# A change to a kernel

A Trainium2 kernel in raw Bass. Each change is traced through the code before it is run; then its result is given, and at the end why.

## The inputs

From the reference program:

~~~python
D_MODEL = 1024
BATCH = 1
SEQ = 256
DEPTH = 2
CHUNK = 64
Q_BLOCK = 128
MEM_LEN = 256
GMLP_BLOCK = 128
A_GROUPS = 4
A_CH = 128
A_WIDTH = A_GROUPS * A_CH
B_HEADS = 4
B_HEAD_DIM = 128
B_WIDTH = B_HEADS * B_HEAD_DIM
C_HEADS = 4
C_QK_DIM = 64
C_V_DIM = 2 * C_QK_DIM
C_WIDTH = C_HEADS * C_V_DIM
D_GROUPS = 8
D_WIDTH = 512
CONV_W = 3
EVEN_IN = 2 * A_WIDTH + 3 * B_WIDTH + B_HEADS
ODD_IN = 2 * (2 * C_HEADS * C_QK_DIM) + C_WIDTH + 3 * D_WIDTH
EVEN_MIX = A_WIDTH + B_WIDTH
ODD_MIX = C_WIDTH + D_WIDTH
M_HEADS = 4
M_HEAD_DIM = D_MODEL // M_HEADS
D_FF = 2816
N_EXPERTS = 8
TOP_K = 2
D_FF_EXPERT = 3584
REL_BUCKETS = 32
REL_MAX_DIST = 128
EPS = 1e-6
N_EVEN = (DEPTH + 1) // 2
N_ODD = DEPTH // 2
HEAD_DIM = 128
RET_HEADS = D_MODEL // (2 * HEAD_DIM)
RET_DK = HEAD_DIM
RET_DV = HEAD_DIM
HGRN_HEADS = D_MODEL // (2 * HEAD_DIM)
HGRN_DK = HEAD_DIM
HGRN_DV = HEAD_DIM
RET_WIDTH = RET_HEADS * RET_DV
HGRN_WIDTH = HGRN_HEADS * HGRN_DV
RET_QK_W = RET_HEADS * RET_DK
def setup_inputs(seed=0):
    out = dict(first_inputs(seed))
    for name, value in second_inputs(seed + 1).items():
        if name != "x":
            out[name + "_2"] = value
    return out
def setup_inputs(seed=0):
    import zlib
    import numpy as np
    out = dict(_drawn_inputs(seed))
    spreads = {}
    factors = {'norm_mem_q': 3.057,
     'norm_mem_kv': 3.335,
     'diff_lambda_q1': 5.048,
     'ret_norm_w_2': 8.0,
     'hgrn_norm_w_2': 8.0,
     'hgrn_lb_logits_2': 8.0,
     'norm1_w_2': 5.809,
     'norm2_w_2': 6.62,
     'ada_b_2': 3.301,
     'conv_b_2': 34.26,
     'final_norm_w_2': 7.366}
    for name, (base, spread) in spreads.items():
        noise = np.random.default_rng([zlib.crc32(name.encode()), seed]).standard_normal(out[name].shape)
        drawn = base * np.exp(spread * noise) if base else spread * noise
        out[name] = __import__('jax').numpy.asarray(drawn.astype(out[name].dtype))
    for name, factor in factors.items():
        out[name] = (out[name] * factor).astype(out[name].dtype)
    return out
~~~

## The kernel

This version passes the check below. Parts that the changes do not touch are left out, as marked.

~~~python
from contextlib import ExitStack
import math
import numpy as np
import concourse.bass as bass
from concourse import mybir
ACT = mybir.ActivationFunctionType
ALU = mybir.AluOpType
F32 = mybir.dt.float32
F32R = mybir.dt.float32r
I32 = mybir.dt.int32
AX = mybir.AxisListType
P = 128
D = 1024
KB = D // P
S = 256
# ... lines 16 to 27 left out
MSLOT = NSLOT + 1
# ... lines 29 to 87 left out
    before = len(units)
# ... lines 89 to 146 left out
class Groups:
    def __init__(self, full, free):
        self.full, self.free = full, free
# ... lines 150 to 158 left out
    def bank(self, key, i=0):
        return self.at[key, i][0]
    def wait_free(self, eng, key, i=0):
        b, n = self.at[key, i]
        if n:
            eng.wait_ge(self.free[b], n)
    def wait_full(self, eng, key, i=0):
        b, n = self.at[key, i]
        eng.wait_ge(self.full[b], n + 1)
    def wait_drained(self, eng, key, i=0):
        b, n = self.at[key, i]
        eng.wait_ge(self.free[b], n + 1)
    def filled(self, ins, key, i=0):
        ins.then_inc(self.full[self.at[key, i][0]], 1)
    def drained(self, ins, key, i=0):
        ins.then_inc(self.free[self.at[key, i][0]], 1)
def build(nc, w, out):
    ctx = ExitStack()
    with ctx:
# ... lines 178 to 200 left out
        cnt_i = sb("cnt_i", [P, 1], I32)
        line = sb("line", [H, SPAN])
        bank = [ctx.enter_context(nc.psum_tensor(f"bank{i}", [P, 512], F32)) for i in range(8)]
# ... lines 204 to 213 left out
        ident, ones, eps = cst("ident"), cst("ones"), cst("eps")
# ... lines 215 to 233 left out
        lg, selr, comb, pos = (tny(16).rearrange("p (t e) -> p t e", t=2) for _ in range(4))
        cntf = tny(8)
        top = tny(2)
        den = tny(2)
        early_root = tny(1)
        both = tny(16).rearrange("p (kb i) -> p kb i", i=2)
# ... lines 240 to 243 left out
        G = Groups(psum_full, psum_free)
        w_full = [sem(f"w_full{i}") for i in range(MSLOT)]
# ... lines 246 to 267 left out
        sems = {k: sem("s_" + k) for k in PER}
        ABSENT = {"sq": (7,), "sqa": (7, 8), "rc": (7,), "xn": (7,)}
        def W(eng, name, inst, k=1):
            inst -= sum(i < inst for i in ABSENT.get(name, ()))
            eng.wait_ge(sems[name], PER[name] * inst + k)
        SPLIT = {k: i for i, k in enumerate(("f", "f.out", "m0.q", "m0.out", "ffn0", "o", "o.out", "m1.q", "m1.out", "b0",
# ... lines 274 to 287 left out
        M1, M2 = moe_sems(1), moe_sems(2)
# ... lines 289 to 296 left out
        loaded, before_moe, load_no = [0] * MSLOT, [0] * MSLOT, []
        for i in range(len(units)):
            if i == U_MOE:
                before_moe = list(loaded)
# ... lines 301 to 305 left out
        quarters, first_quarter, release, wu_count = [], {}, [], 0
# ... lines 307 to 387 left out
        hm = zs(0, 2).rearrange("p (t d) -> p t d", t=2)
        xg = fm(zs(4, 2), KB)
# ... lines 390 to 433 left out
        def wait_unit(eng, i):
            eng.wait_ge(w_full[slot_of(i)], 32 * load_no[i])
# ... lines 436 to 441 left out
        def wait_src(eng, i, kb):
# ... lines 443 to 451 left out
            elif i == 8:
                eng.wait_ge(M1["scd"], 4 * (NE - 1) + kb // 2 + 2)
        @block.sync
        def _(sp):
# ... lines 456 to 462 left out
            sp.dma_start(ring[slot_of(0)][:, 2048:4096], w["stream"][0, :, 2048:4096]).then_inc(w_full[slot_of(0)], 16)
            sp.sem_inc(w_full[slot_of(0)], 16)
            sp.dma_start(const[:, NFIRST:], w["const"][:, NFIRST:]).then_inc(const_late_in, 16)
            def load(i):
# ... lines 467 to 469 left out
                elif i >= U_MOE:
                    sp.wait_ge(M1["used"], 4 * ((NE - 1) * NU + 2 * MSLOT + i - U_MOE + 1))
                half = 1024 if nm.endswith(".d") and j == FB // 4 else 2048
                for k in range(2):
                    a = slice(half * k, half * (k + 1))
                    sp.dma_start(ring[slot_of(i)][:, a], w["stream"][i, :, a]).then_inc(w_full[slot_of(i)], 16)
            def expert_unit(e, j, full):
                s = moe_slot[j % MSLOT]
                for k in range(2):
                    a = slice(2048 * k, 2048 * (k + 1))
                    sp.dma_start(ring[s][:, a], w["experts"][bass.ds(e, 1), j, :, a].rearrange(
                        "o p c -> (o p) c")).then_inc(full[s], 16)
            def rest_of_expert(it, e, m, full):
                for j in range(MSLOT, 21):
                    sp.wait_ge(m["used"], (it * NU + j - MSLOT + 1) * 4)
                    sp.sem_inc(slot_cleared, 1)
                    expert_unit(e, j, full)
            def experts(it0, m, full, first):
                for j in range(MSLOT):
                    first(j)
                    expert_unit(0, j, full)
                with sp.Fori(0, NE - 1) as e:
                    rest_of_expert(e + it0, e, m, full)
                    for j in range(MSLOT):
                        sp.wait_ge(m["used"], ((e + it0) * NU + NU - MSLOT + j + 1) * 4)
                        sp.sem_inc(slot_cleared, 1)
                        expert_unit(e + 1, j, full)
                rest_of_expert(it0 + NE - 1, NE - 1, m, full)
# ... lines 498 to 508 left out
            experts(0, M1, w_full, lambda j: wait_slot_used(sp, U_MOE - NSLOT + j) if j < NSLOT
                    else wait_quarter_used(sp, Q_MOE - 1))
            G.wait_drained(sp, "rp")
            sp.dma_start(swap[:, :], w["late"]).then_inc(swap_in, 16)
            most = sp.value_load(cnt_i[0:1, 0:1])
            with sp.If(most > CAP):
                sp.wait_ge(M1["used"], 4 * NU * NE)
# ... lines 516 to 533 left out
        def _(pe):
# ... lines 535 to 577 left out
            def proj_f(nm, j, key, x_hi=xh, x_lo=xl, have=(ready, ready), order=range(KB), between=None, paired=False):
                if paired:
# ... lines 580 to 582 left out
                    done = two_blocks([bank[G.bank(key, 4 * j + m)][:, 0:S] for m in range(2)], ws, x_hi, x_lo, *have)
                    for m in range(2):
                        G.filled(done[m], key, 4 * j + m)
                for m in range(2 if paired else 0, 4):
# ... lines 587 to 591 left out
                    have_hi, have_lo = have if m == 0 else (ready, ready)
                    G.filled(block_products(bank[G.bank(key, i)][:, 0:S], hi, lo, x_hi, x_lo, have_hi, have_lo, order),
                             key, i)
            def proj_in_two(nm, key, have, order, between):
                have_hi, have_lo = have
                for half in range(2):
                    for m in range(4):
# ... lines 599 to 613 left out
                        if half:
                            G.filled(mm, key, m)
            def proj_t(nm, j, x_hi=xh, x_lo=xl, between=None):
                for q in range(4):
# ... lines 618 to 620 left out
                    for k in range(2):
                        kb = 2 * q + k
                        c = slice(k * 512, (k + 1) * 512)
                        for t in range(NT):
# ... lines 625 to 629 left out
                            if kb == KB - 1:
                                G.filled(mm, nm, 2 * j + t)
                    used(mm, nm, j, q)
            def keep_busy(key, n):
                for _ in range(n):
                    pe.matmul(bank[G.bank(key)][:, 0:S], ident, const[:, 0:S], start=True, stop=True)
            def norm_sums(i):
                key, first = f"nrm{i}", KB - direct(i)
                G.wait_free(pe, key)
                if i in EXPOSED:
                    keep_busy(key, 2)
# ... lines 641 to 647 left out
                G.filled(mm, key)
            def norm_spread(i):
                key = f"spread{i}"
                G.wait_free(pe, key)
                if i in EXPOSED:
                    keep_busy(key, 1)
                W(pe, "rc", i)
                for t in range(NT):
                    mm = pe.matmul(bank[G.bank(key)][:, t * P:(t + 1) * P], rcol[:, i % 2, t:t + 1].to_broadcast([P, P]),
                                   ident, start=True, stop=True)
                G.filled(mm, key)
                if i in EXPOSED:
                    G.wait_drained(pe, f"nrm{i}")
                    keep_busy(f"nrm{i}", 2)
# ... lines 662 to 664 left out
            def head_norm_sums(i, sq):
# ... lines 666 to 673 left out
                G.filled(mm, key)
            def head_norm_spread(i):
                W(pe, "hrc", i)
                for g in range(2):
                    key = f"hb{i}"
                    G.wait_free(pe, key, g)
                    for n in range(4):
                        mm = pe.matmul(bank[G.bank(key, g)][:, n * P:(n + 1) * P],
                                       hcol[:, 4 * g + n:4 * g + n + 1].to_broadcast([P, P]), ident, start=True, stop=True)
                    G.filled(mm, key, g)
            def transposes(i, h):
# ... lines 685 to 687 left out
                for kt in range(2):
                    for t in range(2):
                        mm = pe.transpose(bank[G.bank(key, h)][:, kt * S + t * P:kt * S + (t + 1) * P],
                                          Pb[:, h, t, kt * P:(kt + 1) * P], ident)
                G.filled(mm, key, h)
            def pv(i, h, v):
# ... lines 694 to 699 left out
                G.filled(mm, key, h)
            def ffn(i, ni, inst):
                norm(ni)
                have_hi, have_lo = split_ready(inst)
                for j in range(FB // 2):
                    key = f"ffn{i}.gu{j}"
                    for f in range(2):
                        if j == 0 and f == 0:
# ... lines 708 to 712 left out
                            G.filled(done[1], key, 0)
# ... lines 714 to 720 left out
                        G.filled(mm, key, f)
# ... lines 722 to 740 left out
                for d in range(KB):
                    for q in range(2):
                        mm = out_products(d, FB - 2 + q, *last[q])
                    if d % 2:
                        G.filled(mm, key, d // 2)
            pe.wait_ge(const_in, 16)
            norm(0)
            proj_f("f.q", 0, "f.q", have=split_ready("f"), paired=True)
# ... lines 749 to 753 left out
            G.filled(mm, "f.f")
# ... lines 755 to 759 left out
            G.filled(pe.matmul(bank[G.bank("line")][0:H, 0:SPAN], cols[0:32, COLS["rel"][0]:COLS["rel"][0] + 4],
# ... lines 761 to 764 left out
            for h in range(H):
# ... lines 766 to 774 left out
                G.filled(mm, "f.S", h)
# ... lines 776 to 783 left out
            for g in range(H):
# ... lines 785 to 789 left out
                G.filled(mm, "f.gm", g)
# ... lines 791 to 795 left out
            have = (lambda kb: W(pe, "xh", n, kb + 1),
                    lambda kb: W(pe, "xl", 0, low_base["f.out"] + kb + 1) if kb < 4
                    else G.wait_drained(pe, "f.pv", kb - 4))
            for j in range(2):
                proj_f("f.out", j, "f.res", have=have if j == 0 else (ready, ready))
            def mem_attention(l, ni, smi, pvi):
# ... lines 802 to 807 left out
                for j in range(2):
                    proj_f(f"m{l}.q", j, f"m{l}.q", have=split_ready(f"m{l}.q") if j == 0 else (ready, ready))
                for h in range(H):
# ... lines 811 to 820 left out
                    G.filled(mm, key, h)
# ... lines 822 to 825 left out
                for h in range(H):
# ... lines 827 to 837 left out
                    G.filled(mm, key, h)
                have = (lambda kb: W(pe, "xh", SPLIT[f"m{l}.out"], kb + 1),
                        lambda kb: G.wait_drained(pe, f"m{l}.pv", kb // 2))
                for j in range(2):
                    proj_f(f"m{l}.out", j, f"m{l}.res", have=have if j == 0 else (ready, ready))
# ... lines 843 to 845 left out
            proj_f("o.q", 0, "o.q", have=split_ready("o"), paired=True)
            proj_f("o.k", 0, "o.k")
            pe.wait_ge(tile_in, 16)
            for h in range(H):
                G.wait_free(pe, "o.bm", h)
                G.filled(pe.matmul(bank[G.bank("o.bm", h)][:, 0:S], cst("flip"), tileR[:, h, :],
                                   start=True, stop=True), "o.bm", h)
            def diff_scores(half, key):
                q, k = fm(zs(0)), fm(zs(1))
                for h in range(H):
# ... lines 856 to 862 left out
                    G.filled(mm, key, h)
# ... lines 864 to 875 left out
            proj_in_two("o.out", "o.res", split_ready("o.out"), (4, 5, 6, 7, 0, 1, 2, 3),
                        lambda m: head_norm_sums(0, zs(6)) if m == 1 else head_norm_spread(0) if m == 3 else None)
            proj_f("o.out", 1, "o.res")
            mem_attention(1, 5, 4, 3)
            def router_rows(kb):
                W(pe, "xn", 6, kb + 1)
                for t in range(2):
                    mm = pe.matmul(bank[G.bank("rl")][:, t * NE:(t + 1) * NE], xg[:, kb, t * P:(t + 1) * P],
# ... lines 884 to 903 stand in the diff
            pe.matmul(rp[:, 0:NE], cst("before"), selr[:, 0, :], start=True, stop=True)
            pe.matmul(rp[:, NE:2 * NE], cst("before"), selr[:, 1, :], start=True, stop=False)
# ... lines 906 to 918 stand in the diff
                    if kb % 4 == 3:
                        mm.then_inc(m["gat"], 1)
            def hidden_transposes(it, j, m):
                pe.wait_ge(m["h"], it * NGU + j + 1)
                if j >= 2:
                    pe.wait_ge(m["hlo"], it * NGU + j - 1)
                for k in range(2):
                    mm = pe.transpose(bank[4 + j % 2][:, k * CAP:(k + 1) * CAP], sg[0:CAP, j % 2, k * P:(k + 1) * P],
                                      ident[0:CAP, 0:CAP])
                mm.then_inc(m["ht"], 1)
            def moe(it, m, ahead):
                pe.wait_ge(m["glo"], it * 2 + 2)
                for j in range(NGU):
# ... lines 932 to 941 left out
                    if j == 1:
                        pe.wait_ge(m["scd"], it * 4 + 1)
                        pe.wait_ge(m["selc"], it * 2 + 2)
                        for t in range(2):
                            mm = pe.transpose(bank[6][0:CAP, t * P:(t + 1) * P], selc_t[:, t, :], ident)
# ... lines 947 to 949 left out
                for j in range(7):
# ... lines 951 to 963 left out
                    if j == 3 and ahead:
                        pe.wait_ge(m["hlo"], it * NGU + NGU)
                        gather(it + 1, m)
                pe.wait_ge(m["tev"], it + 1)
                for g in range(4):
                    if g % 2 == 0:
                        pe.wait_ge(m["yev"], it * 2 + g // 2 + 1)
                    if g >= 2:
                        pe.wait_ge(m["scd"], it * 4 + g)
                    for k in range(2):
                        d = 2 * g + k
# ... lines 975 to 981 stand in the diff
            with pe.If(most > CAP):
                pe.wait_ge(M1["scd"], 4 * NE + 1)
                with pe.Fori(0, PASSES - 1) as r:
                    with pe.Fori(0, NE) as e:
                        gather(r * NE + e, M2)
                        moe(r * NE + e, M2, False)
                pe.wait_ge(M2["scd"], 4 * NE * (PASSES - 1) + 1)
            G.wait_free(pe, "nrm8")
# ... lines 990 to 994 left out
            G.filled(mm, "nrm8")
            G.wait_free(pe, "spread8")
            W(pe, "rc", 8)
            for t in range(NT):
                pe.matmul(bank[G.bank("spread8")][:, t * P:(t + 1) * P], root78[:, t:t + 1].to_broadcast([P, P]),
                          ident, start=True, stop=True)
            for t in range(NT):
                mm = pe.matmul(bank[G.bank("spread8")][:, S + t * P:S + (t + 1) * P],
                               quad[:, 2 + t:3 + t].to_broadcast([P, P]), ident, start=True, stop=True)
            G.filled(mm, "spread8")
            pe.wait_ge(swap_in, 16)
            for l in range(2):
# ... lines 1007 to 1009 left out
                proj_f(f"b{l}.hf", 0, f"b{l}.hf", have=split_ready(f"b{l}"), paired=True)
# ... lines 1011 to 1013 left out
                for i in range(4):
# ... lines 1015 to 1018 left out
                    G.filled(pe.matmul(bank[G.bank(f"b{l}.rot", i)][:, :], swp(LATE, "rot"),
# ... lines 1020 to 1023 left out
                for h in range(H):
# ... lines 1025 to 1027 left out
                    G.filled(pe.matmul(bank[G.bank(key, h)][:, S:S + P], rk[:, h, P:S], rq[:, h, P:S],
                                       start=True, stop=True), key, h)
                def level(lv):
# ... lines 1031 to 1039 left out
                    for t in range(2):
# ... lines 1041 to 1044 left out
                        G.filled(mm, key, t)
                def level_x():
                    W(pe, "xx", l, 8)
                    X = fm(zs(9))
                    G.wait_free(pe, f"b{l}.lvx")
                    for h in range(H):
                        mm = pe.matmul(bank[G.bank(f"b{l}.lvx")][:, h * P:(h + 1) * P], X[:, h, 0:P], X[:, h, P:S],
                                       start=True, stop=True)
                    G.filled(mm, f"b{l}.lvx")
                def linear_pv(key, v, sc):
                    for h in range(H):
# ... lines 1056 to 1062 left out
                        if h % 2:
                            G.filled(mm, key, h // 2)
# ... lines 1065 to 1096 left out
        def _(act):
            at = [0]
            def prep(n=1):
                for Q in range(at[0], at[0] + n):
                    nm, j, q = quarters[Q]
# ... lines 1102 to 1105 left out
                    if Q_MOE <= Q < Q_MOE + 4:
                        act.wait_ge(M1["used"], 4 * NU * NE)
# ... lines 1108 to 1126 left out
            def split_x(i, base=None, kbs=range(KB)):
                for kb in kbs:
                    W(act, "xn", i, kb + 1)
                    if base is None:
                        ins = act.activation(XH[:, kb, :], xnb(kb), ACT.Copy)
                    else:
                        ins = act.activation(XH[:, kb, :], xnb(kb), ACT.Identity, bias=modc[:, base + kb:base + kb + 1])
# ... lines 1134 to 1145 left out
            def exps(i, biased, heads=range(H)):
                key, Pb = SM[i]
                for h in heads:
                    W(act, "smax", i, h + 1)
                    for t in range(2):
                        src = Pb[:, h, t, :] if biased else bank[G.bank(key, h)][:, t * S:(t + 1) * S]
                        ins = act.activation(Pb[:, h, t, :], src, ACT.Exp, bias=nmax[:, 2 * h + t:2 * h + t + 1],
# ... lines 1153 to 1185 left out
            link(act, act.activation(f2, f2, ACT.Exp, scale=-1.0), "ac")
# ... lines 1187 to 1215 left out
            act.activation(lbc[:, 0:8], lbc[:, 0:8], ACT.Exp).then_inc(sems["lb2"], 1)
            W(act, "lam1", 0)
            act.activation(lam[:, 2:4], lam[:, 0:2], ACT.Exp).then_inc(sems["lam2"], 1)
# ... lines 1219 to 1246 left out
            def ffn(i, ni, base=None):
# ... lines 1248 to 1254 left out
                split_x(ni, base)
# ... lines 1256 to 1319 left out
            prep(4)
            evac_pT(2)
            G.wait_full(act, "o.gc", 3)
            split_rows(zs(3), 4, lambda b: W(act, "yd", 0, b + 1))
            head_squares("o.pv", zs(6), 1)
            head_root(0)
            split_rows(zs(10), 0, lambda b: W(act, "y", 0, b + 1))
            prep(4)
            G.wait_full(act, "o.pv", 3)
# ... lines 1329 to 1354 stand in the diff
            def moe(it, m, full, base, ahead):
                def turned(j):
                    act.wait_ge(m["ht"], it * NGU + j + 1)
                    act.activation(HE_hi[:, 2 * j * CAP:2 * (j + 1) * CAP],
                                   bank[4 + j % 2][:, 0:2 * CAP], ACT.Copy).then_inc(m["hev"], 1)
                for u in range(NU):
                    if u < NU - 1:
                        high(it, u + 1, m, full, base)
                    elif ahead:
                        high(it + 1, 0, m, full, base)
# ... lines 1365 to 1367 left out
                    if u == 2:
                        act.wait_ge(m["tr"], it + 1)
                        act.activation(selT, bank[6][0:CAP, 0:S], ACT.Copy).then_inc(m["tev"], 1)
                    if 0 < u <= NGU:
                        turned(u - 1)
                    if u == NGU + 3 and ahead:
                        gathered(it + 1, m)
                act.wait_ge(m["used"], (it * NU + NU) * 4)
# ... lines 1376 to 1382 stand in the diff
            with act.If(most > CAP):
                act.wait_ge(M1["scd"], 4 * NE + 1)
                with act.Fori(0, PASSES - 1) as r:
                    with act.Fori(0, NE) as e:
                        gathered(r * NE + e, M2)
                        high(r * NE + e, 0, M2, w_full2, [0] * MSLOT, False)
                        moe(r * NE + e, M2, w_full2, [0] * MSLOT, False)
                act.wait_ge(M2["scd"], 4 * NE * (PASSES - 1) + 1)
            for l in range(2):
# ... lines 1392 to 1408 left out
                act.activation(T10, z, ACT.Exp, scale=-1.0).then_inc(sems["z0"], 1)
                link(act, act.activation(T9, z, ACT.Abs), "ac")
                link(act, act.activation(T9, T9, ACT.Exp, scale=-1.0), "ac")
# ... lines 1412 to 1420 left out
                def level_exp(lv):
                    W(act, "dd", l, lv)
                    act.activation(E, E, ACT.Exp).then_inc(sems["ee"], 1)
# ... lines 1424 to 1456 left out
        def _(dve):
            def dlink(ins):
                link(dve, ins, "dc")
            at = [0]
            waiting = [(l, j, m) for nm, j in units if nm.startswith("ada") for l in [int(nm[3])] for m in range(4)]
            def modulation():
# ... lines 1463 to 1469 left out
                ins = dve.scalar_tensor_tensor(out=prod, in0=prod, scalar=1.0, in1=c_act[:, :], op0=ALU.mult, op1=ALU.mult,
# ... lines 1471 to 1473 left out
            def modulation_done(l):
                W(dve, "adar", l, NADA)
                mods = modc[:, 48 * l:48 * l + 48]
                dlink(dve.tensor_tensor(mods, mods, col("ada_b", 48 * l, 48), ALU.add))
            def low(n=1, rows=True):
                for Q in range(at[0], at[0] + n):
                    nm, j, q = quarters[Q]
# ... lines 1481 to 1485 left out
            def add_squares(i, kbs):
                for kb in kbs:
                    W(dve, "sq", i, kb + 1)
                    ins = dve.tensor_tensor(sqb(i, 0), sqb(i, 0), sqb(i, kb), ALU.add)
# ... lines 1490 to 1493 left out
            def norm_column(i):
                G.wait_drained(dve, f"nrm{i}")
                dve.reciprocal(rcol[:, i % 2, :], rcol[:, i % 2, :]).then_inc(sems["rc"], 1)
# ... lines 1497 to 1510 left out
            def x_low(inst, base=None):
                for kb in range(KB):
                    W(dve, "xh", SPLIT[inst], kb + 1)
                    hi = XH[:, kb, :].bitcast(F32)
                    if base is None:
                        ins = dve.tensor_tensor(xn_r[:, kb, :], xn[:, kb, :], hi, ALU.subtract)
                    else:
                        ins = dve.scalar_tensor_tensor(out=xn_r[:, kb, :], in0=xn[:, kb, :],
                                                       scalar=modc[:, base + kb:base + kb + 1], in1=hi,
                                                       op0=ALU.add, op1=ALU.subtract)
# ... lines 1521 to 1535 left out
            def residual(key, gate=None, blocks=range(8)):
                for m in blocks:
                    G.wait_full(dve, key, m)
                    b = bank[G.bank(key, m)][:, 0:S]
                    if gate is None:
                        ins = dve.tensor_tensor(xT[:, m, :], b, xT[:, m, :], ALU.add)
                    else:
                        ins = dve.scalar_tensor_tensor(out=xT[:, m, :], in0=b, scalar=modc[:, gate + m:gate + m + 1],
                                                       in1=xT[:, m, :], op0=ALU.mult, op1=ALU.add)
                    G.drained(ins, key, m)
            def row_max(i, bias, after=None):
                key, Pb = SM[i]
                for h in range(H):
                    G.wait_full(dve, key, h)
                    src = bank[G.bank(key, h)][:, :].rearrange("p (t k) -> p t k", t=2)
                    if bias is not None:
                        G.drained(dve.tensor_tensor(Pb[:, h, :, :], src, bias(h), ALU.add), key, h)
                        G.wait_drained(dve, key, h)
                        src = Pb[:, h, :, :]
                    dve.tensor_reduce(nmax[:, 2 * h:2 * h + 2], src, AX.X, ALU.max, negate=True)\
# ... lines 1556 to 1558 left out
            def normalise(i, pvi, biased, final=True, heads=range(H)):
                key, Pb = SM[i]
                for h in heads:
                    W(dve, "sexp", i, h + 1)
                    dlink(dve.reciprocal(rinv[:, 2 * h:2 * h + 2], rsum[:, 2 * h:2 * h + 2]))
# ... lines 1564 to 1584 left out
            dve.tensor_scalar(f1, bank[G.bank("f.f")][0:H, 0:S], cols[0:H, COLS["fox_b"][0]:COLS["fox_b"][0] + 1],
                              None, ALU.add).then_inc(sems["fa"], 1)
# ... lines 1587 to 1590 left out
            dve.tensor_tensor_scan(f2, cst("ones")[0:H, 0:1].to_broadcast([H, S]), f1, 0.0, ALU.mult, ALU.add)\
# ... lines 1592 to 1606 left out
            dve.tensor_reduce(vss, zs(9).rearrange("p (g c) -> p g c", g=8), AX.X, ALU.add)\
# ... lines 1608 to 1611 left out
            dlink(dve.reciprocal(rinv, vss))
# ... lines 1613 to 1619 left out
            for g in range(H):
# ... lines 1621 to 1624 left out
                for b in range(NT):
                    ins = dve.scalar_tensor_tensor(out=yg[:, b * P:(b + 1) * P],
                                                   in0=bank[G.bank("f.gm", g)][:, b * P:(b + 1) * P],
                                                   scalar=col("v_gain", g), in1=bs, op0=ALU.mult, op1=ALU.add)
# ... lines 1629 to 1649 left out
            dve.tensor_reduce(lam[:, 0:2], sg[:, 0, 0:128].rearrange("p (a b) -> p a b", a=2), AX.X, ALU.add)\
                .then_inc(sems["lam1"], 1)
            W(dve, "lb2", 0)
            dlink(dve.tensor_tensor(lbc[:, 16:20], lbc[:, 0:4], lbc[:, 4:8], ALU.add))
            dlink(dve.reciprocal(lbc[:, 20:24], lbc[:, 16:20]))
# ... lines 1655 to 1657 left out
            dlink(dve.tensor_tensor(lbc[:, 16:20], lbc[:, 0:4], lbc[:, 4:8], ALU.add))
            dlink(dve.tensor_tensor(lbc[:, 12:16], lbc[:, 16:20], lbc[:, 0:4], ALU.subtract))
            dlink(dve.tensor_scalar(lbc[:, 16:24], lbc[:, 8:16], -1.0, 1.0, ALU.mult, ALU.add))
            W(dve, "lam2", 0)
            dlink(dve.tensor_tensor(lam[:, 4:5], lam[:, 3:4], lam[:, 2:3], ALU.subtract))
            dve.tensor_scalar(lam[:, 5:6], lam[:, 4:5], -LAM_INIT, None, ALU.add)
# ... lines 1664 to 1667 left out
            def mem_attention(l, ni, smi, pvi):
# ... lines 1669 to 1692 left out
                for m in range(8):
# ... lines 1694 to 1700 left out
                    if l == 1:
                        W(dve, "xn", 5, KB)
                        G.wait_drained(dve, f"m{l}.res", m)
                        dve.tensor_scalar(xg[:, m, :], xT[:, m, :], gcol(6)(m), None, ALU.mult).then_inc(sems["xn"], 1)
            def ffn(i, ni, inst, base=None, gate=None):
                norm(ni)
                x_low(inst, base)
# ... lines 1708 to 1722 left out
                for fb in range(FB):
# ... lines 1724 to 1733 left out
                    dlink(dve.scalar_tensor_tensor(
                        out=cv[:, f, 1:S], in0=a[:, 0:S - 1], scalar=col("conv_w2", (3 * l + 1) * FB + fb),
                        in1=cv[:, f, 1:S], op0=ALU.mult, op1=ALU.add))
                    dve.scalar_tensor_tensor(
                        out=cv[:, f, 2:S], in0=a[:, 0:S - 2], scalar=col("conv_w2", 3 * l * FB + fb),
                        in1=cv[:, f, 2:S], op0=ALU.mult, op1=ALU.add).then_inc(sems["cv1"], 1)
# ... lines 1740 to 1750 left out
                for g in range(4):
# ... lines 1752 to 1754 left out
                    if gate is None:
                        ins = dve.tensor_tensor(xT[:, 2 * g:2 * g + 2, :], b[:, :].rearrange("p (a s) -> p a s", a=2),
                                                xT[:, 2 * g:2 * g + 2, :], ALU.add)
                    else:
                        for k in range(2):
                            m = 2 * g + k
                            ins = dve.scalar_tensor_tensor(out=xT[:, m, :], in0=b[:, k * S:(k + 1) * S],
                                                           scalar=modc[:, gate + m:gate + m + 1], in1=xT[:, m, :],
                                                           op0=ALU.mult, op1=ALU.add)
# ... lines 1764 to 1777 left out
            for h in range(H):
                G.wait_full(dve, "o.bm", h)
                b = bank[G.bank("o.bm", h)]
                dve.tensor_tensor(BM[:, h, 0, 0:P], b[:, P:S], cst("chunk_mask")[:, P:2 * P], ALU.add)
                G.drained(dve.tensor_tensor(BM[:, h, 1, :], b[:, 0:S], cst("chunk_mask"), ALU.add), "o.bm", h)
# ... lines 1783 to 1793 left out
            for h in range(H):
                normalise(3, 2, True, final=False, heads=[h])
                W(dve, "p", 1, h + 1)
                dve.scalar_tensor_tensor(out=SM[3][1][:, h, :, :], in0=SM[3][1][:, h, :, :], scalar=lam[:, 5:6],
                                         in1=SM[2][1][:, h, :, :], op0=ALU.mult, op1=ALU.add)\
# ... lines 1799 to 1802 left out
            for m in range(4):
# ... lines 1804 to 1810 left out
                for k, name in ((1, 4), (2, 0)):
                    dlink(dve.scalar_tensor_tensor(out=o4[:, m, k:S], in0=y4[:, m, 0:S - k],
                                                   scalar=col("conv_w", name + m), in1=o4[:, m, k:S],
                                                   op0=ALU.mult, op1=ALU.add))
# ... lines 1815 to 1817 left out
            def head_scaled(i, pvkey, Y, gain, gate=None, pair=2):
                for h in range(H):
# ... lines 1820 to 1824 left out
                    else:
                        ins = dve.scalar_tensor_tensor(out=Y[:, a], in0=b, scalar=gain(h), in1=gate[:, a],
# ... lines 1827 to 1829 left out
            def head_column(i):
                G.wait_drained(dve, f"hn{i}")
                dve.reciprocal(hcol, hcol).then_inc(sems["hrc"], 1)
# ... lines 1833 to 1853 left out
            dlink(dve.tensor_scalar(gA, modc[:, 8:16], 1.0, None, ALU.add))
# ... lines 1855 to 1871 left out
            first = cst("tri").rearrange("p (e j) -> p e j", e=NE).unsqueeze(1).to_broadcast([P, NT, NE, NE])
            dlink(dve.tensor_tensor(eq, other, me, ALU.is_equal))
            dlink(dve.tensor_tensor(eq, eq, first, ALU.mult))
            dlink(dve.tensor_tensor(gt, other, me, ALU.is_gt))
            dlink(dve.tensor_tensor(gt, gt, eq, ALU.add))
            dlink(dve.tensor_reduce(selr, gt, AX.X, ALU.add))
            dlink(dve.tensor_reduce(top, lg, AX.X, ALU.max))
            dlink(dve.tensor_tensor(comb, lg, top.unsqueeze(2).to_broadcast([P, NT, NE]), ALU.subtract))
            dve.memset(tiny[:, 255:256], 0.0).then_inc(sems["r2"], 1)
# ... lines 1881 to 1912 stand in the diff
            def moe(it, e, m, ahead):
                dve.wait_ge(m["sel"], it * 2 + 2)
                for t in range(2):
                    dve.tensor_scalar(selc_t[:, t, :], sel_t[:, t, :], comb[:, t, bass.ds(e, 1)], None, ALU.mult)\
                        .then_inc(m["selc"], 1)
                for u in range(NU):
                    if u < NU - 1:
                        expert_low(it, u + 1, m)
                    elif ahead:
                        expert_low(it + 1, 0, m)
# ... lines 1923 to 1932 left out
                        dve.wait_ge(m["selc"], it * 2 + 2)
                        select(it + 1, e + 1, None, m)
                    if u == NGU + 3 and ahead:
                        low_tokens(it + 1, m)
                for g in range(4):
                    dve.wait_ge(m["sc"], it * 4 + g + 1)
                    dve.tensor_tensor(xT[:, 2 * g:2 * g + 2, :],
                                      bank[6 + g % 2][:, :].rearrange("p (a s) -> p a s", a=2),
# ... lines 1941 to 1948 stand in the diff
            with dve.If(most > CAP):
                dve.wait_ge(M1["scd"], 4 * NE + 1)
                dve.memset(tiny[:, 255:256], 0.0).then_inc(M2["scd"], 1)
                with dve.Fori(0, PASSES - 1) as r:
                    with dve.Fori(0, NE) as e:
                        select(r * NE + e, e, r + 1, M2)
                        low_tokens(r * NE + e, M2)
                        expert_low(r * NE + e, 0, M2)
# ... lines 1957 to 1961 left out
            dlink(dve.tensor_scalar(r7, sums[:, :, 0], 1.0 / D, EPS, ALU.mult, ALU.add))
            dlink(dve.reciprocal(r7, r7))
            G.drained(dve.tensor_tensor(m8, sums[:, :, 1], r7, ALU.mult), "nrm8")
            G.wait_drained(dve, "nrm8")
            dve.tensor_scalar(m8, m8, 1.0 / D, EPS, ALU.mult, ALU.add).then_inc(sems["mp"], 1)
            W(dve, "mq", 0)
            dlink(dve.reciprocal(m8, m8))
            dve.tensor_tensor(root78, m8, r7, ALU.mult).then_inc(sems["rc"], 1)
            def final_rows(kbs):
                for kb in kbs:
                    ins = dve.scalar_tensor_tensor(out=xT[:, kb, :], in0=xT[:, kb, :], scalar=col("norm_final", kb),
# ... lines 1973 to 1977 left out
            for l in range(2):
# ... lines 1979 to 1986 left out
                else:
                    dlink(dve.tensor_scalar(gA, modc[:, o + 8:o + 16], 1.0, None, ALU.add))
# ... lines 1989 to 2000 left out
                dve.tensor_scalar(E, T10, 1.0, LN_SPLIT, ALU.add, ALU.min)
# ... lines 2002 to 2015 left out
                dlink(dve.tensor_tensor(E, E, T10, ALU.add))
                dlink(dve.tensor_tensor(T9, T9, E, ALU.add))
                for h in range(H):
                    a = slice(h * S, (h + 1) * S)
                    dlink(dve.tensor_tensor_scan(z[:, a], swp(LATE, "restart"), T9[:, a], 0.0, ALU.mult, ALU.add))
# ... lines 2021 to 2025 left out
                def halves(ap, m):
                    v = ap.rearrange("p (n two m) -> p n two m", two=2, m=m)
                    return v[:, :, 0, :], v[:, :, 1, :]
                def level_exponents(lv):
                    if lv == 8:
# ... lines 2031 to 2034 left out
                        dve.tensor_tensor(cs(e4, 3), cs(b4, 3), end(2), ALU.add)
                        dve.tensor_tensor(cs(e4, 1), end(1), cs(b4, 1), ALU.subtract)
                        dlink(dve.tensor_tensor(cs(e4, 0), end(0), cs(b4, 0), ALU.subtract))
                        dve.tensor_tensor(cs(e4, 0), cs(e4, 0), end(1), ALU.add).then_inc(sems["dd"], 1)
                        return
                    m = LEVELS[lv - 1]
                    (b0, b1), (e0, e1) = halves(z, m), halves(E, m)
# ... lines 2042 to 2047 left out
                def level_operands(lv):
                    W(dve, "ee", l, lv)
                    m = 2 * CHUNK if lv == 8 else LEVELS[lv - 1]
                    X = zs(9 + lv % 2)
                    (x0, x1), (e0, e1) = halves(X, m), halves(E, m)
                    dve.tensor_tensor(x1, halves(hq, m)[1], e1, ALU.mult)
                    dve.tensor_tensor(x0, halves(kk, m)[0], e0, ALU.mult).then_inc(sems["xx"], 1)
# ... lines 2055 to 2078 left out
                for i in range(2):
# ... lines 2080 to 2088 left out
                    dve.tensor_tensor(x4, x4, tmp, ALU.add).then_inc(sems["rot"], 1)
# ... lines 2090 to 2135 left out
                dlink(dve.tensor_scalar(gA, modc[:, o + 32:o + 40], 1.0, None, ALU.add))
# ... lines 2137 to 2221 left out
~~~

## The check

Each version is built for the chip and then run in the instruction-level simulator with its race detector on. The run must end, and the outputs must be finite and agree with the reference within bounds. A version can fail by a data race, a semaphore race, a deadlock, NaN or inf, wrong values, a read of memory that it has not written, or a refusal by the build. The simulator fills memory that was never written with NaN and refuses most reads of bytes that still belong to an earlier tile. The race detector takes semaphore waits and drains, with what follows from them, as order. Queue order serves between TensorE's matmuls and transposes, except in the row-tile case below; on another engine it does not order a compute instruction's write after an earlier compute instruction's read, whatever the distance. It also counts as data races, when nothing orders them, two engines on one PSUM bank and 32-partition quadrant, reads included; two matmuls from different row tiles of one tiling mode into one bank and quadrant; and two Pool instructions in which different Q7 cores both read or both write the same 16 partitions, the cores being counted from each operand's start partition. A wait on an engine's compute instruction covers its earlier compute instructions. Most reads of SBUF or PSUM bytes last written under another tensor's name are refused, padding included.

## Change 1, to the kernel above

~~~diff
--- before.py
+++ after.py
@@ -884,20 +884,22 @@
                                    col("w_router", kb * NE, NE), start=(kb == 0 and t == 0), stop=(kb == KB - 1),
                                    skip_group_check=True)
                 return mm
-            def router_transposes(g):
-                for t in range(2):
-                    G.wait_free(pe, "hm", 2 * g + t)
-                    for k in range(4):
-                        mm = pe.transpose(bank[G.bank("hm", 2 * g + t)][:, k * P:(k + 1) * P],
-                                          xg[:, 4 * g + k, t * P:(t + 1) * P], ident)
-                    G.filled(mm, "hm", 2 * g + t)
+            def router_transposes(i):
+                g, t = divmod(i, 2)
+                G.wait_free(pe, "hm", i)
+                for k in range(4):
+                    mm = pe.transpose(bank[G.bank("hm", i)][:, k * P:(k + 1) * P],
+                                      xg[:, 4 * g + k, t * P:(t + 1) * P], ident)
+                G.filled(mm, "hm", i)
             G.wait_free(pe, "rl")
             for kb in range(KB - 1):
                 router_rows(kb)
             norm_sums(6)
             G.filled(router_rows(KB - 1), "rl")
-            for g in range(2):
-                router_transposes(g)
+            for i in range(3):
+                router_transposes(i)
+            G.wait_drained(pe, "nrm6")
+            keep_busy("nrm6", 1)
             W(pe, "r1", 0)
             G.wait_free(pe, "rp")
             rp = bank[G.bank("rp")]
@@ -906,13 +908,14 @@
             pe.matmul(rp[:, NE:2 * NE], ones, selr[:, 0, :], start=False, stop=True)
             pe.matmul(rp[:, 2 * NE:3 * NE], ones, selr[:, 0, :], start=True, stop=False)
             G.filled(pe.matmul(rp[:, 2 * NE:3 * NE], ones, selr[:, 1, :], start=False, stop=True), "rp")
+            router_transposes(3)
+            keep_busy("nrm6", 1)
             G.wait_drained(pe, "rp")
-            most = pe.value_load(cnt_i[0:1, 0:1])
-            for i in range(4):
-                G.wait_drained(pe, "hm", i)
-            def gather(it, m):
+            def gather(it, m, have=None):
                 pe.wait_ge(m["sel"], it * 2 + 2)
                 for kb in range(KB):
+                    if have:
+                        have(kb)
                     for t in range(2):
                         mm = pe.matmul(bank[4 + kb // 4][:, (kb % 4) * CAP:(kb % 4 + 1) * CAP],
                                        hm[:, t, kb * P:(kb + 1) * P], sel_t[:, t, :], start=(t == 0), stop=(t == 1))
@@ -975,7 +978,13 @@
                         mm = pe.matmul(bank[6 + g % 2][:, k * S:(k + 1) * S], ysb[:, d * P:(d + 1) * P], selT,
                                        start=True, stop=True)
                     mm.then_inc(m["sc"], 1)
-            gather(0, M1)
+            def have_tokens(kb):
+                if kb % 4 == 0:
+                    for i in (0, 1) if kb == 0 else (2, 3):
+                        G.wait_drained(pe, "hm", i)
+            assert not {G.bank("hm", 2), G.bank("hm", 3)} & {4, 5}
+            gather(0, M1, have_tokens)
+            most = pe.value_load(cnt_i[0:1, 0:1])
             with pe.Fori(0, NE - 1) as e:
                 moe(e, M1, True)
             moe(NE - 1, M1, False)
@@ -1329,26 +1338,24 @@
             mem_high(1)
             prep(4)
             mem_attention(1, 5, 4, 3)
-            def high(it, u, m, full, base, reuse=True):
+            def high(it, u, m, full, base, reuse=True, quarters=range(4)):
                 s = moe_slot[u % MSLOT]
                 act.wait_ge(full[s], it * 96 + 32 * (base[s] + u // MSLOT + 1))
-                for q in range(4):
+                for q in quarters:
                     if reuse:
                         act.wait_ge(m["used"], (it * NU + u - 1) * 4 + q + 1)
                     act.activation(w_hi[q], quarter(u, q), ACT.Copy).then_inc(m["hi"], 1)
             norm(6)
             W(act, "rc", 6)
-            high(0, 0, M1, w_full, before_moe, False)
+            high(0, 0, M1, w_full, before_moe, False, range(0, 2))
             for i in range(4):
-                if i == 3:
-                    W(act, "r2", 0, 1)
-                    act.activation(comb.rearrange("p t e -> p (t e)"), comb.rearrange("p t e -> p (t e)"), ACT.Exp)\
-                        .then_inc(sems["rt"], 1)
                 evac("hm", i, hm[:, i % 2, (i // 2) * 512:(i // 2 + 1) * 512], scale=rcol[:, 0, i % 2:i % 2 + 1], width=512)
-            G.wait_drained(act, "rp")
-            most = act.value_load(cnt_i[0:1, 0:1])
-            def gathered(it, m):
-                for b in range(2):
+            W(act, "r2", 0, 1)
+            act.activation(comb.rearrange("p t e -> p (t e)"), comb.rearrange("p t e -> p (t e)"), ACT.Exp)\
+                .then_inc(sems["rt"], 1)
+            high(0, 0, M1, w_full, before_moe, False, range(2, 3))
+            def gathered(it, m, halves=range(2)):
+                for b in halves:
                     act.wait_ge(m["gat"], it * 2 + b + 1)
                     act.activation(GT_hi[:, 4 * b * CAP:4 * (b + 1) * CAP], bank[4 + b][:, 0:4 * CAP],
                                    ACT.Copy).then_inc(m["gev"], 1)
@@ -1376,7 +1383,11 @@
                 for b in range(2):
                     act.activation(ysb[:, b * 512:(b + 1) * 512], bank[2 + b][0:CAP, :], ACT.Copy)\
                         .then_inc(m["yev"], 1)
-            gathered(0, M1)
+            gathered(0, M1, range(0, 1))
+            high(0, 0, M1, w_full, before_moe, False, range(3, 4))
+            gathered(0, M1, range(1, 2))
+            G.wait_drained(act, "rp")
+            most = act.value_load(cnt_i[0:1, 0:1])
             with act.Fori(0, NE - 1) as e:
                 moe(e, M1, w_full, before_moe, True)
             moe(NE - 1, M1, w_full, before_moe, False)
@@ -1881,32 +1892,31 @@
             sel2, comb2 = selr.rearrange("p t e -> p (t e)"), comb.rearrange("p t e -> p (t e)")
             dve.tensor_scalar(sel2, sel2, 2.0, None, ALU.is_lt).then_inc(sems["r1"], 1)
             W(dve, "r1", 0)
-            W(dve, "rt", 0)
-            dlink(dve.tensor_tensor(comb2, comb2, sel2, ALU.mult))
-            dlink(dve.tensor_reduce(den, comb, AX.X, ALU.add))
-            dlink(dve.reciprocal(den, den))
-            for t in range(2):
-                dlink(dve.tensor_scalar(comb[:, t, :], comb[:, t, :], den[:, t:t + 1], None, ALU.mult))
+            def shares():
+                W(dve, "rt", 0)
+                dlink(dve.tensor_tensor(comb2, comb2, sel2, ALU.mult))
+                dlink(dve.tensor_reduce(den, comb, AX.X, ALU.add))
+                dlink(dve.reciprocal(den, den))
+                for t in range(2):
+                    dlink(dve.tensor_scalar(comb[:, t, :], comb[:, t, :], den[:, t:t + 1], None, ALU.mult))
             G.wait_full(dve, "rp")
             rp = bank[G.bank("rp")]
             dlink(dve.tensor_copy(pos.rearrange("p t e -> p (t e)"), rp[:, 0:2 * NE]))
             dlink(dve.tensor_reduce(cntf[:, 0:1], rp[:, 2 * NE:3 * NE], AX.X, ALU.max))
             G.drained(dve.tensor_copy(cnt_i[:, :], cntf[:, 0:1]), "rp")
-            G.wait_drained(dve, "rp")
-            most = dve.value_load(cnt_i[0:1, 0:1])
             def select(it, e, r, m):
                 slots = cst("iota")[:, 0:CAP] if r is None else cst("iota")[:, bass.ds(r * CAP, CAP)]
                 for t in range(2):
                     dve.tensor_scalar(sel_t[:, t, :], slots, pos[:, t, bass.ds(e, 1)], selr[:, t, bass.ds(e, 1)],
                                       ALU.is_equal, ALU.mult).then_inc(m["sel"], 1)
-            def low_tokens(it, m):
-                for b in range(2):
+            def low_tokens(it, m, halves=range(2)):
+                for b in halves:
                     a = slice(4 * b * CAP, 4 * (b + 1) * CAP)
                     dve.wait_ge(m["gev"], it * 2 + b + 1)
                     dve.tensor_tensor(GT_lo[:, a], bank[4 + b][:, 0:4 * CAP], GT_hi[:, a].bitcast(F32), ALU.subtract)\
                         .then_inc(m["glo"], 1)
-            def expert_low(it, u, m):
-                for q in range(4):
+            def expert_low(it, u, m, quarters=range(4)):
+                for q in quarters:
                     dve.wait_ge(m["hi"], (it * NU + u) * 4 + q + 1)
                     dve.tensor_tensor(quarter(u, q, ring_r), quarter(u, q),
                                       w_hi[q].bitcast(F32), ALU.subtract).then_inc(m["lo"], 1)
@@ -1941,8 +1951,14 @@
                                       xT[:, 2 * g:2 * g + 2, :], ALU.add).then_inc(m["scd"], 1)
             dve.memset(tiny[:, 255:256], 0.0).then_inc(M1["scd"], 1)
             select(0, 0, None, M1)
-            expert_low(0, 0, M1)
-            low_tokens(0, M1)
+            expert_low(0, 0, M1, range(0, 2))
+            low_tokens(0, M1, range(0, 1))
+            expert_low(0, 0, M1, range(2, 3))
+            low_tokens(0, M1, range(1, 2))
+            expert_low(0, 0, M1, range(3, 4))
+            shares()
+            G.wait_drained(dve, "rp")
+            most = dve.value_load(cnt_i[0:1, 0:1])
             with dve.Fori(0, NE - 1) as e:
                 moe(e, e, M1, True)
             moe(NE - 1, NE - 1, M1, False)
~~~

### Trace

1. The hunks in order.
 - PE, router transposes: `router_transposes(i)` now does one "hm" group. Groups 0 to 2 come before the "rp" products, followed by a wait on nrm6 drained and one `keep_busy("nrm6", 1)`.
 - PE after "rp": group 3 and a second `keep_busy` are issued. The four hm waits and `value_load` move, and `gather` gains `have`.
 - PE before the loop: `have_tokens`, an assert on the banks of hm 2 and 3, and `most` after gather 0.
 - ACT: `high` takes `quarters`. Two quarters come before the four evacuations, then the Exp on `comb`, then quarter 2. `gathered` takes `halves`.
 - ACT before the loop: half 0, quarter 3, half 1, then `most`.
 - DVE: `shares()` wraps the rt wait and the share arithmetic. `low_tokens` and `expert_low` take ranges, and `most` moves.
 - DVE before the loop: the pieces interleave, then `shares()` and `most`.

2. Transpose indices. The old loop wrote group 2g+t from `xg[:, 4*g + k, t*P:...]`. With `divmod(i, 2)`, i=0 gives (0,0), i=1 (0,1), i=2 (1,0), i=3 (1,1), so group i equals 2g+t. ACT evacuates i to `hm[:, i % 2, (i // 2) * 512:...]`, with t = i%2 and blocks 4(i//2) to 4(i//2)+3. The layouts agree.

3. Does the first gather read hm before it is written? For kb=0, `have(0)` waits for hm 0 and 1, which are columns 0..511 for both t. Products kb 0..3 read columns 0..511. At kb=4 the wait covers hm 2 and 3, columns 512..1023. The `drained` increment comes from the evacuating activation, which also writes hm. Every read is covered. Later gathers pass no `have`, and hm is complete by then.

4. Does gather write a PSUM bank that still has a reader? kb 0..3 write bank 4 and kb 4..7 write bank 5. If hm 0 or 1 lies there, it was waited for at kb=0. hm 2 and 3 are kept out of banks 4 and 5 by `assert not {G.bank("hm", 2), G.bank("hm", 3)} & {4, 5}`. "rp" is drained through `G.wait_drained(pe, "rp")`. "rl" is read by DVE ahead of the r1 chain that PE waits on. The bank table itself is left out, so the assert's value cannot be computed here; if it were false the build would stop.

5. `keep_busy("nrm6", 1)` writes `bank[G.bank("nrm6")][:, 0:S]` with `start=True`. The reader of nrm6 is past, because `G.wait_drained(pe, "nrm6")` precedes the first call. Could the bank hold live hm or rp data? The live groups rl, nrm6, hm 0..3 and rp number seven, which fit in eight banks. rl and nrm6 are open together, so they differ. Whether an hm or rp group reuses nrm6's bank is in left-out lines; nothing printed shows a collision. The operands `ident` and `const[:, 0:S]` are those of the existing helper. Later PE writers of that bank follow on the PE queue, and the Trainium skill states that matmuls start and complete in program order.

6. Can group 3 after "rp" close a cycle? PE waits for r1, which DVE gives after the logits without needing ACT's Exp. rp fills, then hm 3 fills. ACT does hi 1 and 2, evacuates 0..3, waits for r2 (given before r1 on DVE), and does the Exp. DVE used to wait for rt before rp; it now needs only rp full. `wait_free(hm, 3)` needs the bank's previous group, and with distinct banks that is an older, drained one. No cycle appears.

7. Counts in the interleaved prologue. ACT issues hi 1, 2, evacuations, rt, hi 3, gev 1 (on gat 1), hi 4, gev 2 (on gat 2). DVE issues sel 1, 2, lo 1, 2 (on hi 1, 2), glo 1 (on gev 1), lo 3 (on hi 3), glo 2 (on gev 2), lo 4 (on hi 4), then shares on rt. PE needs sel ≥ 2 and hm 0 and 1 for gat 1, hm 2 and 3 for gat 2, then glo ≥ 2 in moe. ACT's hi 3 precedes gev 1 and its hi 4 precedes gev 2, so DVE's order matches. Totals at loop entry are hi 4, lo 4, gev 2 and glo 2, as the `it`-based formulas expect. Each of the sel, hi, lo, gev, glo, gat and rt semaphores keeps one incrementing engine.

8. `shares()` moved after select. Does `select` read `comb`? It reads `pos` and `selr` only. `comb` is first needed in `moe` for `selc_t`, after shares' dlinked multiplications. ACT's Exp on `comb` waits for r2 and DVE touches `comb` again only after rt. pos, cntf and cnt_i are other tiles, so no overlapping access arises.

9. `most`. cnt_i is written by the DVE copy that drains "rp". PE, ACT and DVE each wait for rp drained before `value_load`: PE before gather, ACT and DVE immediately before the load. Nothing printed rewrites cnt_i in between. The registers are used only after the loops.

10. Lost ordering. Formerly rp full implied all transposes were done, and rp drained implied rt. Now DVE's `select` can write `sel_t` while transpose 3 still reads `xg` (zs(4,2)). That would be a race only if `sel_t` shared those bytes; its placement is left out. GT_hi and GT_lo writes follow gat, which follows transpose 3 on PE, so they stay ordered. The sync engine's `swap` DMA also follows rp drained; the moved work reads ident, const, xg, ring and rcol among others, none of it under the name `swap`.

11. PSUM bank sharing between engines. ACT reads bank 4 on gat 1 while PE writes bank 5. DVE reads bank 4 after gev 1. ACT reads bank 5 on gat 2 while DVE may still read bank 4: different banks. PE returns to them only after glo 2.

12. Weighing. Index maps, semaphore counts and the order of waits all close on printed lines. The riskiest new access is the gather's write of bank 4 and read of hm's first half before hm 2 and 3 drain; `have_tokens` and the bank assert close it. What remains is placement in left-out lines: `sel_t` against `xg`, and nrm6's bank against rp and hm. No printed line shows an overlap, so the forecast is a pass.

Verdict before the run: it passes the check (chance of passing: 80 in 100).

### Result

The version passed the check. It also gave the right result on a Trainium2 chip.

## Why change 1 passed

A near version failed with a data race:

~~~text
PsumBankConflict: PSUM bank conflict (core 0): Activation READ(bank4) and the earlier PE WRITE(bank4) both use PSUM bank 4, partitions 0-31, and nothing orders them: the earlier instruction is PE instruction #4534 and engine Activation is only synchronized with PE instructions through #4519.
Prior Instruction I-7025 :  PE Matmult out=[dt.float32@bank4_set:[[512, 128], [1, 256]]] in=[dt.float32@const_set:[[1121, 128], [1, 256]], dt.float32@const_set:[[1121, 128], [1, 128]]] start_tensor_calc=True stop_tensor_calc=True tile_size=(128, 128) tile_position=(0, 0) 
[cut]
~~~

From that version to this one:

~~~diff
--- before.py
+++ after.py
@@ -899,4 +899,5 @@
             for i in range(3):
                 router_transposes(i)
+            G.wait_drained(pe, "nrm6")
             keep_busy("nrm6", 1)
             W(pe, "r1", 0)
@@ -982,5 +983,5 @@
                     for i in (0, 1) if kb == 0 else (2, 3):
                         G.wait_drained(pe, "hm", i)
-            assert not {G.bank("hm", 2), G.bank("hm", 3)} & {4}
+            assert not {G.bank("hm", 2), G.bank("hm", 3)} & {4, 5}
             gather(0, M1, have_tokens)
             most = pe.value_load(cnt_i[0:1, 0:1])
~~~

The place most easily broken is the first `keep_busy("nrm6", 1)`. It writes `bank[G.bank("nrm6")][:, 0:S]` while the reader of the norm sums may still be at work, on another engine. In this version `G.wait_drained(pe, "nrm6")` stands directly before it, so PE writes only after the drain increment; the second `keep_busy` comes later on the same PE queue.

The near version lacks that line. Its message names a PE Matmult with a 256-column output in bank 4, both inputs from `const_set`, which fits `keep_busy`, and an Activation read of bank 4, likely the read that drains nrm6. The instruction numbers agree: the last `router_rows` gives 2 matmuls, three `router_transposes` give 12, and `keep_busy` gives 1, so 15, and 4519 + 15 = 4534. Activation's known point is thus likely the last matmul of `norm_sums(6)`, counting matmuls and transposes only.

The rule comes from the message and from the Trainium skill's PSUM page: two engines may not use one bank and quadrant at once unless something orders them. The other differing hunk widens an assert; gather writes bank 5 only after hm 2 and 3 are drained, so it does not cause this message.

The trace in hindsight. Step 5 decided it: it quoted `G.wait_drained(pe, "nrm6")` ahead of the first `keep_busy`. Step 8's "only" is loose, since `select` also reads `cst("iota")`, but it does not read `comb`. The counts hold on recount: seven live groups in step 5, and hi 4, lo 4, gev 2, glo 2 at loop entry in step 7.

Steps 4, 5, 6 and 10 rested partly on left-out lines: the bank table, the reader of rl and the placement of `sel_t`. In the simulator the result settles their doubts: the assert holds, and no race came from nrm6's bank against hm or rp, or from `sel_t` against `xg`. Step 12 ranked the gather's write of bank 4 as riskiest; the near run shows the filler write was the one that failed.

To carry over. When filler matmuls are added into a PSUM bank whose last result another engine still reads, check that a wait of PE covers that read (here the wait for the reader's drain increment) before the first filler write.
